# A change to a kernel

A Trainium2 kernel in Tile. Each change is traced through the code before it is run; then its result is given, and at the end why.

## The inputs

From the reference program:

~~~python
D_MODEL = 1024
BATCH = 1
SEQ = 1024
DEPTH = 2
GDN_HEADS = 4
GDN_DK = 128
GDN_DV = 128
GDN_CHUNK = 64
CONV_K = 4
MLA_HEADS = 8
MLA_Q_LORA = 384
MLA_KV_LORA = 256
MLA_NOPE = 128
MLA_ROPE = 64
MLA_DV = 128
ROPE_THETA = 10000.0
Q_BLOCK = 128
LRU_WIDTH = 512
LRU_BLOCKS = 8
LRU_BW = LRU_WIDTH // LRU_BLOCKS
RG_C = 8.0
RMS_EPS = 1e-6
L2_EPS = 1e-6
GDN_WIDTH = GDN_HEADS * GDN_DV
MLA_WIDTH = MLA_HEADS * MLA_DV
MIX_WIDTH = GDN_WIDTH + MLA_WIDTH + LRU_WIDTH
MLA_QK = MLA_NOPE + MLA_ROPE
IN_SPLITS = (GDN_HEADS * GDN_DK, GDN_HEADS * GDN_DK, GDN_WIDTH, GDN_HEADS, GDN_HEADS, GDN_WIDTH,
             MLA_Q_LORA, MLA_KV_LORA, MLA_ROPE, MLA_WIDTH,
             LRU_WIDTH, LRU_WIDTH)
IN_WIDTH = sum(IN_SPLITS)
kernel_name = "hybrid_gdn_mla_rglru_parallel_heads"
~~~

The reference program's inputs, by name, type and shape:

~~~text
x: float32 [1, 1024, 1024]
norm_gain: float32 [2, 1024]
w_in: float32 [2, 1024, 4808]
gdn_conv_w: float32 [2, 4, 1536]
gdn_a_log: float32 [2, 4]
gdn_dt_bias: float32 [2, 4]
gdn_out_norm: float32 [2, 128]
mla_q_norm: float32 [2, 384]
mla_w_uq: float32 [2, 384, 1536]
mla_kv_norm: float32 [2, 256]
mla_w_ukv: float32 [2, 256, 2048]
lru_conv_w: float32 [2, 4, 512]
lru_conv_b: float32 [2, 512]
lru_w_r: float32 [2, 8, 64, 64]
lru_b_r: float32 [2, 512]
lru_w_i: float32 [2, 8, 64, 64]
lru_b_i: float32 [2, 512]
lru_a_param: float32 [2, 512]
w_out: float32 [2, 2048, 1024]
final_norm: float32 [1024]
~~~

## The kernel

This version passes the check below. Parts that the changes do not touch are left out, as marked.

~~~python
import itertools
from contextlib import contextmanager
import numpy as np
import concourse.bass as bass
import concourse.tile as tile
from concourse import mybir
F32 = mybir.dt.float32
F32R = mybir.dt.float32r
AF = mybir.ActivationFunctionType
ALU = mybir.AluOpType
AX = mybir.AxisListType
T = 1024
DM = 1024
L = 2
H2 = 512
EPS = 1e-6
BIG = 1.0e30
C_NG = 0
C_GCONV = 8
C_LCONV = C_GCONV + 48
C_LCB = C_LCONV + 16
C_LBR = C_LCB + 4
C_LBI = C_LBR + 4
C_LAP = C_LBI + 4
C_QN = C_LAP + 4
C_KVN = C_QN + 3
C_ON = C_KVN + 2
C_ALOG = C_ON + 1
C_DTB = C_ALOG + 4
C_FN = C_DTB + 4
NPAR = C_FN + 8
K_ID = 0
K_U = 128
K_H0 = 256
K_H1 = 384
K_MA = 512
K_MT = 640
K_MZ = 768
K_CAUS = 896
K_ONE = 1024
NCON = 1152
MT_MISC = 0
MT_Q = 1
MT_K = 5
MT_V = 9
MT_GZ = 13
MT_MZ = 17
MT_LX = 25
MT_LZ = 29
MT_MQ = 33
MT_MKV = 36
NMT = 38
class Trunk:
    LOW = 20000
    PROJ = 0
    def __init__(self, tc, i, o):
        self.tc, self.nc, self.i, self.o = tc, tc.nc, i, o
    @contextmanager
    def prio(self, d):
        self.tc.cur_priority += d
        yield
        self.tc.cur_priority -= d
    def big(self):
        return self.pb.tile([128, T], F32, name="pbig", tag="pbig")
    def bank(self, tag):
        return self.ps.tile([128, H2], F32, name="ps" + tag, tag=tag)
    def act(self, out, in_, func, **kw):
        self.nc.scalar.activation(out, in_, func, **kw)
    def stt(self, out, in0, s, in1, op0, op1):
        self.nc.vector.scalar_tensor_tensor(out, in0, s, in1, op0, op1)
    def tt(self, out, a, b, op):
        self.nc.vector.tensor_tensor(out, a, b, op)
    def gts(self, out, a, s):
        self.nc.gpsimd.tensor_scalar(out, a, s, 1.0, ALU.mult, ALU.mult)
    def load_w(self, src, nk, cols):
        nc = self.nc
        n = nk * cols
        st = self.pw.tile([128, self.wn], F32, name="wst", tag="wst")
        nc.sync.dma_start(st[:, :n], src.rearrange("p k c -> p (k c)"))
        hi = self.pw.tile([128, self.wn], F32R, name="whi", tag="whi")
        lo = self.pw.tile([128, self.wn], F32R, name="wlo", tag="wlo")
        with self.prio(-self.LOW):
            if self.wn == 512:
                nc.scalar.copy(hi[:, :n], st[:, :n])
            else:
                nc.vector.tensor_copy(hi[:, :n], st[:, :n])
            nc.gpsimd.tensor_tensor(lo[:, :n], st[:, :n], hi[:, :n].bitcast(F32), ALU.subtract)
        return (hi[:, :n].rearrange("p (k c) -> p k c", k=nk),
                lo[:, :n].rearrange("p (k c) -> p k c", k=nk))
    def mm3(self, out, pairs):
        nc = self.nc
        n = len(pairs)
        for j, (ah, al, bh, bl) in enumerate(pairs):
            nc.tensor.matmul(out, ah, bh, start=(j == 0), stop=False)
            nc.tensor.matmul(out, ah, bl, start=False, stop=False)
            nc.tensor.matmul(out, al, bh, start=False, stop=(j == n - 1))
    def split(self, hi, lo, x, eng=None):
        self.nc.scalar.copy(hi, x)
        (eng or self.nc.vector).tensor_tensor(lo, x, hi.bitcast(F32), ALU.subtract)
    def in_tile(self, l, m):
        hi, lo = self.load_w(self.i["w_in"][l, m], 8, 128)
        p = self.big()
        with self.prio(self.LOW):
            for n in range(2):
                s = slice(n * H2, (n + 1) * H2)
                self.mm3(p[:, s], [(hi[:, k], lo[:, k], self.hh[k][:, s], self.hl[k][:, s]) for k in range(8)])
        return p
    def conv(self, y, p, w, bias=None):
        if bias is None:
            self.act(y, p, AF.Copy, scale=w[:, 3:4])
        else:
            self.act(y, p, AF.Identity, scale=w[:, 3:4], bias=bias)
        for d in (1, 2, 3):
            self.stt(y[:, d:], p[:, : T - d], w[:, 3 - d : 4 - d], y[:, d:], ALU.mult, ALU.add)
    def silu2(self, out, z):
        self.act(out, z, AF.Tanh, scale=0.5)
        self.stt(out, out, 1.0, z, ALU.add, ALU.mult)
    def c4(self, name):
        return self.pa.tile([128, T], F32, name=name, tag="c4", bufs=4)
    def newton(self, r, x):
        self.tt(x, x, r, ALU.mult)
        self.tt(x, x, r, ALU.mult)
        self.nc.vector.tensor_scalar(x, x, -0.5, 1.5, ALU.mult, ALU.add)
        self.tt(r, r, x, ALU.mult)
    def add_squares(self, alloc, acc, x, eng):
        sq = alloc("sq")
        self.act(sq, x, AF.Square)
        if acc is None:
            return sq
        eng.tensor_tensor(acc, acc, sq, ALU.add)
        return acc
    def rms_bcast(self, alloc, acc, n, ch, tag, fine=False):
        nc = self.nc
        r = alloc("rb")
# ... lines 135 to 145 left out
    def norm_half(self, alloc, xs, acc, n, gain, tag):
        r = self.rms_bcast(alloc, acc, H2, DM, tag)
        s = slice(n * H2, (n + 1) * H2)
        for k in range(8):
            h = alloc("hf")
            self.stt(h, xs[k], gain[:, k : k + 1], r, ALU.mult, ALU.mult)
            self.split(self.hh[k][:, s], self.hl[k][:, s], h)
    def new_h(self):
        self.hh = [self.ph.tile([128, T], F32R, name="h", tag="h") for _ in range(8)]
        self.hl = [self.ph.tile([128, T], F32R, name="h", tag="h") for _ in range(8)]
    def gates(self, l):
# ... lines 157 to 161 left out
        gt = pa.tile([128, 8, 64], F32, name="gt")
# ... lines 163 to 167 left out
        beta = pa.tile([128, 8, 4], F32, name="beta")
        self.act(beta, gt[:, :, 0:4], AF.Tanh, scale=0.5)
        nc.vector.tensor_scalar(beta, beta, 0.5, 0.5, ALU.mult, ALU.add)
        x1 = pa.tile([128, 8, 4], F32, name="x1")
        self.tt(x1, gt[:, :, 32:36], b3(par[:, C_DTB : C_DTB + 4]), ALU.add)
        na = pa.tile([128, 4], F32, name="na")
        self.act(na, par[:, C_ALOG : C_ALOG + 4], AF.Exp)
        sp = pa.tile([128, 8, 4], F32, name="sp")
        self.softplus(sp, x1, "gsp", [128, 8, 4])
        g = pa.tile([128, 8, 4], F32, name="g")
        self.stt(g, sp, -1.0, b3(na), ALU.mult, ALU.mult)
        gf = g.rearrange("p a b -> p (a b)")
        pc = self.bank("pr")
# ... lines 181 to 183 left out
        gs = pa.tile([128, 96], F32, name="gs")
        nc.vector.tensor_copy(gs, pc[:, :96])
        gc = gs[:, 0:32]
        ge = pa.tile([128, 96], F32, name="ge")
        self.act(ge, gs, AF.Exp)
        dec = pa.tile([128, 32], F32, name="dec")
# ... lines 190 to 194 left out
    def softplus(self, out, x, tag, shape):
        t = self.pg.tile(shape, F32, name="spt", tag=tag)
        self.act(t, x, AF.Abs)
        self.act(t, t, AF.Exp, scale=-1.0)
        self.act(t, t, AF.Ln, bias=1.0)
        self.stt(out, x, 0.0, t, ALU.max, ALU.add)
    def gdn_qkv(self, l, pr, kind, hd, P):
# ... lines 202 to 204 left out
        y = pa.tile([128, T], F32, name="kT", tag="kT", bufs=2) if kind == 1 else self.c4("y")
        c0 = C_GCONV + (kind * 4 + h) * 4
        with self.prio(-self.LOW):
# ... lines 208 to 214 left out
            wq = pa.tile([128, 8, 256], F32, name="wq", tag="wq", bufs=2)
# ... lines 216 to 225 left out
    def gdn_new(self):
        return {"kT": [], "vT": [], "wq": [], "ktok": [], "vtok": [], "attn": [], "u": {}, "kd": {},
                "sq": self.pa.tile([128, 8, 2], F32, name="sqk", tag="sqk", bufs=2)}
    def combos(self, q):
        return [(c, 2 * q + c // 2, c % 2, slice(c * 128, c * 128 + 128)) for c in range(4)]
    def gdn_tok(self, pr, P):
        nc, pa = self.nc, self.pa
        sk = pa.tile([128, 16], F32, name="sk", tag="sk", bufs=2)
        for q in range(4):
            for src, dst in (("kT", "ktok"), ("vT", "vtok")):
# ... lines 236 to 238 left out
                kt = pa.tile([128, H2], F32, name=dst, tag="kv2", bufs=8)
                nc.scalar.copy(kt, pk)
                P[dst].append(kt)
                if src == "kT":
                    j = pa.tile([128, 128], F32, name="junk", tag="junk", bufs=1)
                    for c, u, hd, cs in self.combos(q):
                        self.act(j, kt[:, cs], AF.Square, accum_out=sk[:, q * 4 + c : q * 4 + c + 1])
        sm = lambda n: pa.tile([128, 16], F32, name=n, tag=n, bufs=2)
# ... lines 247 to 260 left out
    def gdn_pre(self, pr, P, q):
        nc, pa, con = self.nc, self.pa, self.con
        ea = pa.tile([128, H2], F32, name="ea", tag="w1", bufs=1)
        et = pa.tile([128, H2], F32, name="et", tag="w2", bufs=1)
# ... lines 265 to 281 left out
        a = pa.tile([128, H2], F32, name="a", tag="am", bufs=2)
        for c, u, hd, cs in self.combos(q):
            self.stt(a[:, cs], pk[:, cs], P["nbr2"][:, q * 4 + c : q * 4 + c + 1], ea[:, cs], ALU.mult, ALU.mult)
        nc.sync.dma_start(self.dn[pr][:, q * H2 : (q + 1) * H2], a)
        pq = self.bank("pr")
        for c, u, hd, cs in self.combos(q):
            nc.tensor.matmul(pq[:, cs], P["kT"][hd][:, u * 128 : u * 128 + 128], P["wq"][hd][:, u, 64:192], start=True, stop=True)
        at = pa.tile([128, H2], F32, name="at", tag="attn", bufs=4)
        self.tt(at, pq, et, ALU.mult)
        P["attn"].append(at)
    def blocks(self, dram, b):
        return bass.AP(dram.tensor, dram.offset + b * (32 * 2048 + 32), [[128, 16], [2048, 32], [1, 32]])
    def gdn_inverse(self, pr):
        nc, pa = self.nc, self.pa
        nn = pa.tile([128, 32, 32], F32, name="inv", tag="inv", bufs=1)
        tmp = pa.tile([64, 256], F32, name="itmp", tag="itmp", bufs=1)
        n, nt = nn[0:64], nn[64:128]
        for b in range(4):
            nc.sync.dma_start(n[16 * b : 16 * b + 16], self.blocks(self.dn[pr], b))
        nc.vector.memset(n.rearrange("p i j -> p (i j)")[:, 0::33], 1.0)
        for k in range(1, 31):
# ... lines 303 to 308 left out
        for b in range(4):
            nc.sync.dma_start(self.blocks(self.dn[pr], b), n[16 * b : 16 * b + 16])
            nc.sync.dma_start(self.blocks(self.dz[pr], b), nt[16 * b : 16 * b + 16])
    def gdn_prep(self, pr, P, q):
        nc, pa, con = self.nc, self.pa, self.con
        qs = slice(q * H2, (q + 1) * H2)
        M = pa.tile([128, H2], F32, name="mt", tag="am", bufs=2)
        nc.sync.dma_start(M, self.dn[pr][:, qs])
        TT = pa.tile([128, H2], F32, name="tq", tag="tmat", bufs=1)
        nc.sync.dma_start(TT, self.dz[pr][:, qs])
        bv = pa.tile([128, H2], F32, name="bv", tag="bv", bufs=1)
        bk = pa.tile([128, H2], F32, name="bk", tag="bk", bufs=1)
        kd = pa.tile([128, H2], F32, name="kd", tag="kd", bufs=2)
        for c, u, hd, cs in self.combos(q):
# ... lines 323 to 326 left out
            self.gts(kd[:, cs], P["ktok"][q][:, cs], self.dec[:, gj : gj + 1])
        pz = self.bank("pr")
        for c, u, hd, cs in self.combos(q):
            nc.tensor.matmul(pz[:, cs], M[:, cs], TT[:, cs], start=True, stop=True)
        z = pa.tile([128, H2], F32, name="z", tag="w1", bufs=1)
        q4 = lambda ap: ap.rearrange("p (c j) -> p c j", c=4)
        self.tt(q4(z), q4(pz), con[:, K_MZ : K_MZ + 128].unsqueeze(1).to_broadcast([128, 4, 128]), ALU.mult)
        py = self.bank("pr")
        for c, u, hd, cs in self.combos(q):
            nc.tensor.matmul(py[:, cs], M[:, cs], z[:, cs], start=True, stop=True)
        tf = pa.tile([128, H2], F32, name="tf", tag="w2", bufs=1)
        self.tt(tf, py, TT, ALU.add)
        pw = self.bank("pr")
        for c, u, hd, cs in self.combos(q):
            nc.tensor.matmul(pw[:, cs], bk[:, cs], tf[:, cs], start=True, stop=True)
        for hd in range(2):
            base = P["wq"][hd][:, 2 * q : 2 * q + 2, 0:64]
            dst = bass.AP(base.tensor, base.offset, [list(base.ap[0]), list(base.ap[1]), [192, 2], [1, 64]])
            nc.scalar.copy(dst, pw.rearrange("p (u h c j) -> p u h c j", u=2, h=2, c=2)[:, :, hd])
        pu = self.bank("pr")
        for c, u, hd, cs in self.combos(q):
            nc.tensor.matmul(pu[:, cs], tf[:, cs], bv[:, cs], start=True, stop=True)
        uu = pa.tile([128, H2], F32, name="uu", tag="uu", bufs=2)
        nc.scalar.copy(uu, pu)
        P["u"][q], P["kd"][q] = uu, kd
    def gdn_scan(self, pr, P, q):
        nc, pa = self.nc, self.pa
        if q == 0:
            P["S"] = [pa.tile([128, 128], F32, name="S", tag="S", bufs=4) for _ in range(2)]
# ... lines 356 to 359 left out
        for ul in range(2):
            u = 2 * q + ul
            vn = pa.tile([128, 256], F32, name="vn", tag="vn", bufs=2)
            oq = pa.tile([128, 256], F32, name="qs", tag="qs", bufs=2)
            for par in range(2):
                r0 = 64 * par
                mine, other = slice(r0, r0 + 64), slice(64 - r0, 128 - r0)
                pS = self.bank("sc")
                pD = self.bank("sc")
                hs = [(hd, slice(hd * 128, hd * 128 + 128), u * 4 + 2 * pr + hd) for hd in range(2)]
                for hd, cs, gj in hs:
                    nc.tensor.matmul(pS[:, cs], P["wq"][hd][:, u, 128 * par : 128 * par + 128], S[hd], start=True, stop=True)
                self.tt(vn[mine, :], uu[mine, ul * 256 : ul * 256 + 256], pS[mine, :256], ALU.subtract)
                for hd, cs, gj in hs:
                    cq = slice((ul * 2 + hd) * 128, (ul * 2 + hd) * 128 + 128)
                    nc.tensor.matmul(pD[:, cs], kd[mine, cq], vn[mine, cs], start=True, stop=True)
                for hd, cs, gj in hs:
                    self.stt(S[hd], S[hd], self.egl[:, 32 * par + gj : 32 * par + gj + 1], pD[:, cs], ALU.mult, ALU.add)
                nc.scalar.copy(oq[mine, :], pS[other, 0:256])
            pO = self.bank("pr")
            for hd in range(2):
                cs = slice(hd * 128, hd * 128 + 128)
                cq = slice((ul * 2 + hd) * 128, (ul * 2 + hd) * 128 + 128)
                nc.tensor.matmul(pO[:, cs], P["attn"][q][:, cq], vn[:, cs], start=True, stop=True)
            for hd in range(2):
                cs = slice(hd * 128, hd * 128 + 128)
                cq = slice((ul * 2 + hd) * 128, (ul * 2 + hd) * 128 + 128)
                gj = u * 4 + 2 * pr + hd
                self.stt(o[:, cq], oq[:, cs], self.eg[:, gj : gj + 1], pO[:, cs], ALU.mult, ALU.add)
    def gdn_norm(self, pr, P):
        nc, pa = self.nc, self.pa
        jk = pa.tile([128, 128], F32, name="junk", tag="junk", bufs=1)
        ms = pa.tile([128, 16], F32, name="ms", tag="ms", bufs=2)
# ... lines 393 to 399 left out
        for q in range(4):
            o = P["attn"][q]
            for c, u, hd, cs in self.combos(q):
                self.gts(o[:, cs], o[:, cs], ms[:, 4 * q + c : 4 * q + c + 1])
            pt = self.bank("pr")
            for c, u, hd, cs in self.combos(q):
                j = hd * 256 + (c // 2) * 128
                nc.tensor.transpose(pt[:, j : j + 128], o[:, cs], self.ident)
            gz = pa.tile([128, H2], F32, name="gzh", tag="gzh", bufs=2)
            for hd in range(2):
# ... lines 410 to 413 left out
    def gate_split(self, p, scal, z, oh, ol):
        f = self.pf.tile([128, H2], F32, name="of", tag="of", bufs=2)
        self.stt(f, p, scal, z, ALU.mult, ALU.mult)
        self.split(oh, ol, f, self.nc.gpsimd)
    def gate_tile(self, l, m, dst):
        p = self.in_tile(l, m)
        z = self.c4("z")
        with self.prio(-self.LOW):
            self.silu2(z, p)
        self.nc.sync.dma_start(dst, z)
    def lru_params(self, l):
        nc, par = self.nc, self.par
        c8 = self.pg.tile([128, 4], F32, name="c8")
        n = self.pg.tile([128, 4], F32, name="nlap")
        nc.vector.tensor_scalar(n, par[:, C_LAP : C_LAP + 4], -1.0, None, ALU.mult)
        self.softplus(c8, n, "lsp", [128, 4])
        c8n = self.pg.tile([128, 4], F32, name="c8n")
        nc.vector.tensor_scalar(c8n, c8, -8.0, None, ALU.mult)
        nc.vector.tensor_scalar(c8, c8, 8.0, None, ALU.mult)
        self.c8, self.c8n = c8, c8n
    def lru(self, l):
        nc, pa, par = self.nc, self.pa, self.par
        st, res = [], []
        for m in range(4):
            p = self.in_tile(l, MT_LX + m)
            u = pa.tile([128, T], F32, name="u", tag="lu", bufs=4)
            with self.prio(-self.LOW):
                self.conv(u, p, par[:, C_LCONV + 4 * m : C_LCONV + 4 * m + 4], bias=par[:, C_LCB + m : C_LCB + m + 1])
            uh = pa.tile([128, T], F32R, name="uh", tag="uh", bufs=1)
            ul = pa.tile([128, T], F32R, name="ul", tag="ul", bufs=1)
            self.split(uh, ul, u, nc.gpsimd)
            hi, lo = self.load_w(self.i["w_lru"][l, m], 2, 128)
            gt = []
            for k in range(2):
                t = pa.tile([128, T], F32, name="lg", tag=("lr", "li")[k], bufs=4)
                cb = (C_LBR, C_LBI)[k] + m
                for n in range(2):
                    s = slice(n * H2, (n + 1) * H2)
                    pg = self.bank("sc")
                    self.mm3(pg, [(hi[:, k], lo[:, k], uh[:, s], ul[:, s])])
                    self.act(t[:, s], pg, AF.Sigmoid, bias=par[:, cb : cb + 1])
                gt.append(t)
            r, ii = gt
            self.tt(u, u, ii, ALU.mult)
            th = ii
            self.act(th, r, AF.Tanh, scale=self.c8[:, m : m + 1])
            st.append((u, r, th))
        for m in range(4):
            u, a, th = st[m]
            self.act(a, a, AF.Exp, scale=self.c8n[:, m : m + 1])
            a2 = pa.tile([128, T], F32, name="a2", tag="lt", bufs=2)
            self.act(a2, a, AF.Square)
            self.stt(th, a2, 1.0, th, ALU.add, ALU.mult)
        for m in range(4):
            u, a, th = st[m]
            self.act(th, th, AF.Sqrt)
            self.tt(u, u, th, ALU.mult)
            nc.vector.tensor_tensor_scan(th, a, u, 0.0, ALU.mult, ALU.add)
        for m in range(4):
            p = self.in_tile(l, MT_LZ + m)
            z = pa.tile([128, T], F32, name="lz", tag="lt", bufs=2)
            with self.prio(-self.LOW):
                self.silu2(z, p)
            oh = pa.tile([128, T], F32R, name="oh", tag="lo", bufs=8)
            ol = pa.tile([128, T], F32R, name="ol", tag="lo", bufs=8)
            for n in range(2):
                s = slice(n * H2, (n + 1) * H2)
                self.gate_split(st[m][2][:, s], 0.5, z[:, s], oh[:, s], ol[:, s])
            res.append((oh, ol))
        oa = []
        for h in range(4):
            f = pa.tile([128, T], F32, name="oaf", tag="li", bufs=4)
            nc.sync.dma_start(f, self.oad[h])
            oh = pa.tile([128, T], F32R, name="oah", tag="lu", bufs=4)
            ol = pa.tile([128, T], F32R, name="oal", tag="lr", bufs=4)
            self.split(oh, ol, f, nc.gpsimd)
            oa.append((oh, ol))
        return oa + res
    def lat_q(self, l):
        nc, par = self.nc, self.par
        acc = None
        for m in range(3):
            p = self.in_tile(l, MT_MQ + m)
            f = self.c4("mqf")
            with self.prio(-self.LOW):
                self.act(f, p, AF.Copy, scale=par[:, C_QN + m : C_QN + m + 1])
                nc.sync.dma_start(self.latd[m], f)
                acc = self.add_squares(self.c4, acc, p, nc.gpsimd)
            yield
        pq = self.bank("pr")
        for t in range(8):
            nc.tensor.matmul(pq[:, t : t + 1], acc[:, t * 128 : t * 128 + 128], self.con[:, K_ONE : K_ONE + 1], start=True, stop=True)
        ms = self.pg.tile([128, 8], F32, name="msq")
        sq = self.pg.tile([128, 8], F32, name="scq")
# ... lines 508 to 510 left out
        self.newton(sq, ms)
        nc.vector.tensor_scalar(sq, sq, 192.0 ** -0.5, None, ALU.mult)
        self.scq = sq
    def lat_kv(self, l):
        nc, par = self.nc, self.par
        raw, acc = [], None
        for m in range(2):
            p = self.in_tile(l, MT_MKV + m)
# ... lines 519 to 523 left out
            if m == 0:
                yield
        r = self.rms_bcast(self.c4, acc, T, 256, "pr", fine=True)
        for m in range(2):
            self.stt(raw[m], raw[m], par[:, C_KVN + m : C_KVN + m + 1], r, ALU.mult, ALU.mult)
            nc.sync.dma_start(self.latd[3 + m], raw[m])
        yield
    def split_latents(self):
        nc, lat = self.nc, self.ph
        self.mqs, self.mkvs = [], []
        for m in (3, 4, 0, 1, 2):
            f = lat.tile([128, T], F32, name="latf", tag="h")
            nc.sync.dma_start(f, self.latd[m])
            hi = lat.tile([128, T], F32R, name="lh", tag="h")
            lo = lat.tile([128, T], F32R, name="ll", tag="h")
            self.split(hi, lo, f, nc.gpsimd if m % 2 else None)
            (self.mqs if m < 3 else self.mkvs).append((hi, lo))
        cs = lat.tile([128, T], F32, name="cos", tag="h")
        sn = lat.tile([128, T], F32, name="sin", tag="h")
        nc.sync.dma_start(cs, self.i["rope"][0])
        nc.sync.dma_start(sn, self.i["rope"][1])
        self.cos, self.sin = cs, sn
        kx = lat.tile([128, T], F32, name="kx", tag="h")
        nc.sync.dma_start(kx[0:64], self.krd)
        kp = lat.tile([128, T], F32R, name="kp", tag="h")
        kl = lat.tile([128, T], F32R, name="kl", tag="h")
        for n in range(2):
            s = slice(n * H2, (n + 1) * H2)
            kr = self.rope(kx[0:64, s], 64, s)
            nc.scalar.copy(kp[0:64, s], kr)
            nc.scalar.copy(kp[64:128, s], kr)
            self.tt(kl[0:64, s], kr, kp[0:64, s].bitcast(F32), ALU.subtract)
        self.kp, self.kl = kp, kl
    SWAP = [j ^ 1 for j in range(32)]
    def rope(self, x, n, s):
        nc = self.nc
        w = self.ph.tile([128, 2, H2], F32, name="rw", tag="h")
        sw, rt = w[:n, 0], w[:n, 1]
        nc.vector.stream_shuffle(sw, x, self.SWAP)
        self.tt(rt, x, self.cos[:n, s], ALU.mult)
        nc.gpsimd.tensor_tensor(sw, sw, self.sin[:n, s], ALU.mult)
        nc.gpsimd.tensor_tensor(rt, rt, sw, ALU.add)
        return rt
    def halves(self, tag, bufs):
        return [self.pc.tile([128, H2], F32R, name=tag, tag=tag, bufs=bufs) for _ in range(2)]
    def attn_q_rope(self, l, pr, res):
        nc = self.nc
        hi, lo = self.load_w(self.i["w_uq"][l, 8 + pr], 3, 128)
        res.extend([self.halves("qr", 6), self.halves("qr", 6)])
        for n in range(2):
            s = slice(n * H2, (n + 1) * H2)
            p = self.bank("pj")
            with self.prio(self.PROJ):
                self.mm3(p, [(hi[:, k], lo[:, k], self.mqs[k][0][:, s], self.mqs[k][1][:, s]) for k in range(3)])
            y = self.rope(p, 128, s)
            for hd in range(2):
                src = y[64 * hd : 64 * hd + 64]
                q = res[hd][n]
                nc.scalar.copy(q[0:64], src)
                self.tt(q[64:128], src, q[0:64].bitcast(F32), ALU.subtract)
            yield
    def attn_proj(self, src, w, nk, tag, bufs, res):
        hi, lo = self.load_w(w, nk, 128)
        for n in range(2):
            s = slice(n * H2, (n + 1) * H2)
            h, lw = self.halves(tag, bufs)
            p = self.bank("pj")
            with self.prio(self.PROJ):
                self.mm3(p, [(hi[:, k], lo[:, k], src[k][0][:, s], src[k][1][:, s]) for k in range(nk)])
            with self.prio(-self.LOW):
                self.split(h, lw, p)
            res.append((h, lw))
            yield
    def attn_v(self, l, pr, V):
        hi, lo = self.load_w(self.i["w_uv"][l, pr], 2, 256)
        for b in range(4):
            p = self.bank("pj")
            for a in range(2):
                t = 2 * b + a
                ts = slice(t * 128, t * 128 + 128)
                with self.prio(self.PROJ):
                    self.mm3(p[:, a * 256 : a * 256 + 256],
                             [(self.mkvs[k][0][:, ts], self.mkvs[k][1][:, ts], hi[:, k], lo[:, k]) for k in range(2)])
            vh = self.pc.tile([128, H2], F32R, name="vh", tag="v", bufs=8)
            vl = self.pc.tile([128, H2], F32R, name="vl", tag="v", bufs=8)
            with self.prio(-self.LOW):
                self.split(vh, vl, p)
            V.append((vh, vl))
            yield
    def attn_scores(self, sb, q, qr, k, P):
        nc, pc, con = self.nc, self.pc, self.con
        qh, ql = q[sb]
        for qi in range(4):
            qb = sb * 4 + qi
            qs = slice(qi * 128, qi * 128 + 128)
            w = 128 * (qb + 1)
            pieces = [(0, w)] if w <= H2 else [(0, w // 2), (w // 2, w)]
            n = len(pieces)
            mx = pc.tile([128, 8], F32, name="mx", tag="mx", bufs=6)
            S = []
            for j, (k0, k1) in enumerate(pieces):
                ps = self.pb.tile([128, H2], F32, name="pS", tag="S")
                a = k0
                while a < k1:
                    e = min(k1, (a // H2 + 1) * H2)
                    kh, kl = k[a // H2]
                    ks = slice(a % H2, (e - 1) % H2 + 1)
                    out = ps[:, a - k0 : e - k0]
                    nc.tensor.matmul(out, qh[:, qs], kh[:, ks], start=True, stop=False)
                    nc.tensor.matmul(out, qh[:, qs], kl[:, ks], start=False, stop=False)
                    nc.tensor.matmul(out, ql[:, qs], kh[:, ks], start=False, stop=False)
                    nc.tensor.matmul(out, qr[sb][:, qs], self.kp[:, a:e], start=False, stop=False)
                    nc.tensor.matmul(out, qr[sb][0:64, qs], self.kl[0:64, a:e], start=False, stop=True)
                    a = e
                if j == n - 1:
                    dg = ps[:, k1 - k0 - 128 : k1 - k0]
                    self.tt(dg, dg, con[:, K_CAUS : K_CAUS + 128], ALU.add)
                S.append(ps[:, : k1 - k0])
                nc.vector.tensor_reduce(mx[:, j : j + 1], S[j], AX.X, ALU.max, negate=True)
            sc = self.scq[:, qb : qb + 1]
            if n == 2:
                self.stt(mx[:, 2:3], mx[:, 0:1], mx[:, 1:2], sc, ALU.min, ALU.mult)
            else:
                self.tt(mx[:, 2:3], mx[:, 0:1], sc, ALU.mult)
            pt = self.pp.tile([128, 512 * (sb + 1)], F32, name="P", tag=f"P{2 * (sb + 1)}", bufs=4)
            for j, (k0, k1) in enumerate(pieces):
                self.act(pt[:, k0:k1], S[j], AF.Exp, scale=sc, bias=mx[:, 2:3], accum_out=mx[:, 3 + j : 4 + j])
            if n == 2:
                self.tt(mx[:, 3:4], mx[:, 3:4], mx[:, 4:5], ALU.add)
            nc.vector.reciprocal(mx[:, 5:6], mx[:, 3:4])
            self.gts(pt[:, :w], pt[:, :w], mx[:, 5:6])
            P.append(pt)
            yield
    def attn_out(self, h, sb, P, V, oh, ol):
        nc, pc = self.nc, self.pc
        s = slice(sb * H2, (sb + 1) * H2)
        mz = pc.tile([128, H2], F32, name="mz", tag="mzh", bufs=1)
        nc.sync.dma_start(mz, self.mzd[h][:, s])
        po = self.bank("po")
        nkb = 4 * sb + 4
        for kb in range(nkb):
            q0 = max(0, kb - 4 * sb)
            tp = self.bank("tp")
            for qi in range(q0, 4):
                nc.tensor.transpose(tp[:, qi * 128 : qi * 128 + 128], P[qi][:, kb * 128 : kb * 128 + 128], self.ident)
            th = pc.tile([128, H2], F32R, name="pth", tag="pth", bufs=2)
            tl = pc.tile([128, H2], F32R, name="ptl", tag="ptl", bufs=2)
            w = slice(q0 * 128, H2)
            self.split(th[:, w], tl[:, w], tp[:, w])
            vh, vl = V[kb // 2]
            v0 = (kb % 2) * 256 + (h % 2) * 128
            vs = slice(v0, v0 + 128)
            nc.tensor.matmul(po[:, w], vh[:, vs], th[:, w], start=(kb == 0), stop=False)
            nc.tensor.matmul(po[:, w], vl[:, vs], th[:, w], start=False, stop=False)
            nc.tensor.matmul(po[:, w], vh[:, vs], tl[:, w], start=False, stop=(kb == nkb - 1))
            if kb < nkb - 1:
                yield
        self.gate_split(po, 0.5, mz, oh[:, s], ol[:, s])
    def out_tile(self, hi, lo, ops, n, tag, xt, xin, xout):
        nc = self.nc
        s = slice(n * H2, (n + 1) * H2)
        nc.sync.dma_start(xt, xin[:, s])
        p = self.bank(tag)
        with self.prio(self.OUTP):
            self.mm3(p, [(hi[:, k], lo[:, k], a[:, s], b[:, s]) for k, (a, b) in enumerate(ops)])
        with self.prio(-self.LOW):
            self.tt(xt, p, xt, ALU.add)
        if xout is not None:
            nc.sync.dma_start(xout[:, s], xt)
    def out_proj(self, wsrc, ops, xin, xout, tag):
        for m in range(8):
            hi, lo = self.load_w(wsrc[m], len(ops), 128)
            for n in range(2):
                xt = self.px.tile([128, H2], F32, name="xt", tag="xt")
                self.out_tile(hi, lo, ops, n, tag, xt, xin[m], xout[m])
                yield
    def out_proj_last(self, wsrc, ops, xin, xout, alloc):
        for n in range(2):
            xs, acc = [], None
            for m in range(8):
                hi, lo = self.load_w(wsrc[m], len(ops), 128)
                xt = self.pc.tile([128, H2], F32, name="xk", tag=("q", "qr")[n] if m < 6 else "k", bufs=6 if m < 6 else 8)
                self.out_tile(hi, lo, ops, n, "pj", xt, xin[m], xout and xout[m])
                with self.prio(-self.LOW):
                    acc = self.add_squares(alloc, acc, xt, (self.nc.gpsimd, self.nc.vector)[n])
                xs.append(xt)
            yield n, xs, acc
    def load_par(self, l):
        self.par = self.pg.tile([128, NPAR], F32, name="par", tag="par", bufs=2)
        self.nc.sync.dma_start(self.par, self.i["par"][l])
    def build(self):
        tc, nc, i = self.tc, self.nc, self.i
        PS = bass.MemoryType.PSUM
        DR = bass.MemoryType.DRAM
        sb = lambda name, bufs=1: tc.tile_pool(name=name, bufs=bufs, reuse_waits="tile")
        ps = lambda name, bufs: tc.tile_pool(name=name, bufs=bufs, space=PS, reuse_waits="tile")
        with sb("pk") as pk, sb("pg") as self.pg, sb("pf", 2) as self.pf, sb("ph", 16) as self.ph, \
                tc.tile_pool(name="pd", bufs=1, space=DR) as self.pd:
            self.con = pk.tile([128, NCON], F32, name="con")
            ep = pk.tile([128, 2], F32, name="ep")
# ... lines 724 to 726 left out
            dr = lambda name, p=128, n=T: self.pd.tile([p, n], F32, name=name)
# ... lines 728 to 735 left out
            with sb("p0") as p0, ps("ps0", 2) as self.ps:
                xs = []
                for n in range(2):
                    xs.append([p0.tile([128, H2], F32, name=f"x0_{n}_{k}") for k in range(8)])
                    for k in range(8):
                        nc.sync.dma_start(xs[n][k], i["x"][k][:, n * H2 : (n + 1) * H2])
                    if n == 0:
                        nc.sync.dma_start(self.con, i["con"])
                        self.ident = self.con[:, K_ID : K_ID + 128]
                        self.load_par(0)
                zz = p0.tile([128, H2], F32, name="zz")
# ... lines 747 to 750 left out
                al = lambda name: p0.tile([128, H2], F32, name=name, tag=name, bufs=6)
                for n in range(2):
                    acc = None
                    for k in range(8):
                        acc = self.add_squares(al, acc, xs[n][k], nc.vector)
                    self.norm_half(al, xs[n], acc, n, self.par[:, C_NG : C_NG + 8], "st")
            xin = [i["x"][k] for k in range(8)]
            for l in range(L):
                xd = [[dr(f"x_{l}_{g}_{m}") for m in range(8)] for g in range(5 if l < L - 1 else 4)]
                with sb(f"pw{l}", 2) as self.pw, ps(f"pb{l}", 2) as self.pb, ps(f"ps{l}", 2) as self.ps:
                    self.wn = 1024
                    with sb(f"pa{l}") as self.pa:
                        self.phase_a(l)
                    with sb(f"pl{l}") as self.pa, sb(f"px{l}", 3) as self.px:
                        for _ in self.out_proj(i["w_o1"][l], self.lru(l), xin, xd[0], "pr"):
                            pass
                with sb(f"pp{l}") as self.pp, sb(f"px{l}c", 2) as self.px, sb(f"pw{l}c", 2) as self.pw, \
                        sb(f"pc{l}") as self.pc, ps(f"pb{l}c", 3) as self.pb, ps(f"po{l}c", 1) as self.p1, \
                        ps(f"pj{l}c", 2) as self.pj, ps(f"pt{l}c", 2) as self.pt:
                    self.wn = 512
                    self.phase_c(l, xd)
                xin = xd[-1]
    def phase_a(self, l):
        self.OUTP = self.LOW
        self.onh = self.pg.tile([128, 1], F32, name="onh")
        self.nc.vector.tensor_scalar(self.onh, self.par[:, C_ON : C_ON + 1], 0.5, None, ALU.mult)
        self.gates(l)
        self.lru_params(l)
        def qkv(pr, P):
            for kind in (1, 2, 0):
                for hd in range(2):
                    self.gdn_qkv(l, pr, kind, hd, P)
                    yield
        def gate(ms, dst):
            for m, d in zip(ms, dst):
                self.gate_tile(l, m, d)
                yield
        P = [None, None]
        P[0] = self.gdn_new()
        for _ in qkv(0, P[0]):
            pass
        gz = [gate([MT_GZ + 2 * pr, MT_GZ + 2 * pr + 1], self.gzd[2 * pr : 2 * pr + 2]) for pr in range(2)]
        mz = gate([MT_MZ + h for h in range(8)], self.mzd)
        def fill0():
            yield from gz[0]
            yield from itertools.islice(mz, 8 - self.MZ1)
            P[1] = self.gdn_new()
            yield from qkv(1, P[1])
        def fill1():
            yield from self.lat_kv(l)
            yield from self.lat_q(l)
            yield from gz[1]
            yield from mz
        for pr, fill, n in ((0, fill0(), self.FILL[0]), (1, fill1(), self.FILL[1])):
            def go(k):
                for _ in range(k):
                    next(fill, None)
            Q = P[pr]
            self.gdn_tok(pr, Q)
            go(n[0])
            for q in range(4):
                self.gdn_pre(pr, Q, q)
                go(n[1])
            self.gdn_inverse(pr)
            go(n[2])
            self.gdn_prep(pr, Q, 0)
            go(n[3])
            for q in range(4):
                if q < 3:
                    self.gdn_prep(pr, Q, q + 1)
                self.gdn_scan(pr, Q, q)
                go(n[4])
            self.gdn_norm(pr, Q)
            go(99)
    MZ1 = 4
    FILL = ((1, 1, 2, 0, 1), (1, 0, 3, 0, 2))
    def phase_c(self, l, xd):
        nc, i = self.nc, self.i
        pools = {"tp": self.pt, "pj": self.pj, "po": self.p1}
        self.bank = lambda tag: pools[tag].tile([128, H2], F32, name="ps" + tag, tag=tag)
        self.OUTP = self.PROJ
        self.split_latents()
        al = lambda name: self.pc.tile([128, H2], F32, name=name, **{
            "sq": dict(tag="pth", bufs=2), "rb": dict(tag="mzh", bufs=1), "hf": dict(tag="v", bufs=8)}[name])
        q, k, qr, V, ops = ([[] for _ in range(9)] for _ in range(5))
        def proj_q(h):
            return self.attn_proj(self.mqs, i["w_uq"][l, h], 3, "q", 6, q[h])
        def proj_k(h):
            return self.attn_proj(self.mkvs, i["w_uk"][l, h], 2, "k", 8, k[h])
        def weave(*streams):
            at = sorted(((j + 0.5) / n, a) for a, (g, n) in enumerate(streams) for j in range(n))
            for _, a in at:
                next(streams[a][0], None)
            for g, n in streams:
                for _ in g:
                    pass
        def chain(*gens):
            for g in gens:
                yield from g
        for g in (proj_k(0), self.attn_q_rope(l, 0, qr[0]), proj_q(0)):
            for _ in g:
                pass
        pv, outp = iter(()), iter(())
        for h in range(8):
            pr = h // 2
            ops[h] = tuple(self.pc.tile([128, T], F32R, name="o", tag="ob", bufs=6) for _ in range(2))
            for sb in range(2):
                P = []
                sc = (self.attn_scores(sb, q[h], qr[pr][h % 2], k[h], P), 4)
                if h % 2 == 0 and sb == 0:
                    pj = (chain(self.attn_v(l, pr, V[pr]), proj_k(h + 1)), 6)
                elif h % 2 == 0:
                    if pr:
                        outp = self.out_proj(i["w_o2"][l, pr - 1], ops[h - 2 : h], xd[pr - 1], xd[pr], "pj")
                    pj = (chain(itertools.islice(outp, 8), proj_q(h + 1)), 10 if pr else 2)
                elif sb == 0:
                    pj = (outp, 8)
                elif h < 7:
                    pj = (chain(self.attn_q_rope(l, pr + 1, qr[pr + 1]), proj_q(h + 1), proj_k(h + 1)), 6)
                else:
                    pj = (iter(()), 0)
                weave(sc, (pv, 4 + 4 * (1 - sb)), pj)
                pv = self.attn_out(h, sb, P, V[pr], *ops[h])
        for _ in pv:
            pass
        if l < L - 1:
            self.load_par(l + 1)
            self.new_h()
            for n, xs, acc in self.out_proj_last(i["w_o2"][l, 3], ops[6:8], xd[3], xd[4], al):
                self.norm_half(al, xs, acc, n, self.par[:, C_NG : C_NG + 8], "po")
        else:
            for n, xs, acc in self.out_proj_last(i["w_o2"][l, 3], ops[6:8], xd[3], None, al):
                s = slice(n * H2, (n + 1) * H2)
                r = self.rms_bcast(al, acc, H2, DM, "po")
                for k in range(8):
                    f = al("hf")
                    self.stt(f, xs[k], self.par[:, C_FN + k : C_FN + k + 1], r, ALU.mult, ALU.mult)
                    nc.sync.dma_start(self.o["y"][k][:, s], f)
        del self.bank
def rope_order():
    p = np.empty(64, np.int64)
    p[0::2] = np.arange(32)
    p[1::2] = np.arange(32, 64)
    return p
def constants():
    con = np.zeros((128, NCON), np.float32)
    j, i = np.meshgrid(np.arange(128), np.arange(128), indexing="ij")
    same = (j // 64) == (i // 64)
# ... lines 899 to 907 left out
    inv = (1.0 / (np.float32(10000.0) ** (np.arange(0, 64, 2, dtype=np.float32) / np.float32(64)))).astype(np.float32)
    ang = (np.arange(T, dtype=np.float32)[None, :] * inv[:, None]).astype(np.float32)
    cos, sin = np.cos(ang), np.sin(ang)
    rope = np.zeros((2, 64, T), np.float32)
# ... lines 912 to 914 left out
def kblocks(w, nk, cols):
    a = w.reshape(w.shape[0], nk, 128, w.shape[2] // cols, cols)
    return np.ascontiguousarray(a.transpose(0, 3, 2, 1, 4))
def lay_out(inp):
# ... lines 919 to 927 left out
    par = np.zeros((L, 128, NPAR), np.float32)
    t = lambda v: v.reshape(L, -1, 128).transpose(0, 2, 1)
    par[:, :, C_NG : C_NG + 8] = t(f["norm_gain"])
    par[:, :, C_GCONV : C_GCONV + 48] = f["gdn_conv_w"].reshape(L, 4, 12, 128).transpose(0, 3, 2, 1).reshape(L, 128, 48)
# ... lines 932 to 938 left out
    par[:, :, C_ON : C_ON + 1] = t(f["gdn_out_norm"])
    par[:, :, C_ALOG : C_ALOG + 4] = f["gdn_a_log"][:, None, :]
    par[:, :, C_DTB : C_DTB + 4] = f["gdn_dt_bias"][:, None, :]
    par[:, :, C_FN : C_FN + 8] = f["final_norm"].reshape(8, 128).T[None]
    a["par"] = par
    g = np.zeros((L, 4, 128, 2, 128), np.float32)
    for k, wn in enumerate(("lru_w_r", "lru_w_i")):
        wb = f[wn].reshape(L, 4, 2, 64, 64)
        g[:, :, 0:64, k, 0:64] = wb[:, :, 0]
# ... lines 948 to 956 left out
    wo = f["w_out"]
    a["w_o1"] = kblocks(np.concatenate([wo[:, 0:512], wo[:, 1536:2048]], axis=1), 8, 128)
    a["w_o2"] = np.stack([kblocks(wo[:, 512 + 256 * p : 768 + 256 * p], 2, 128) for p in range(4)], axis=1)
    a["con"], a["rope"] = constants()
    return a
def kernel(**inputs):
    import concourse.bacc as bacc
    from concourse.bass_utils import run_bass_kernel_spmd
    arrays = {"in_" + k: v for k, v in lay_out(inputs).items()}
    nc = bacc.Bacc("TRN2", target_bir_lowering=False, num_devices=1)
    ins = {k[3:]: nc.dram_tensor(k, v.shape, mybir.dt.from_np(v.dtype), kind="ExternalInput").ap() for k, v in arrays.items()}
    out = nc.dram_tensor("out_y", (8, 128, T), F32, kind="ExternalOutput").ap()
    with tile.TileContext(nc) as tc:
        Trunk(tc, ins, {"y": out}).build()
    r = run_bass_kernel_spmd(nc, [arrays], core_ids=[0])
    y = np.asarray(r.results[0]["out_y"]).reshape(DM, T).T
    return np.ascontiguousarray(y).reshape(1, T, DM)
~~~

## The check

Each version is built for the chip and then run in the instruction-level simulator with its race detector on. The run must end, and the outputs must be finite and agree with the reference within bounds. A version can fail by a data race, a semaphore race, a deadlock, NaN or inf, wrong values, a read of memory that it has not written, or a refusal by the build. The simulator fills memory that was never written with NaN and refuses most reads of bytes that still belong to an earlier tile. Tile gives a tile its slot at its first write; tiles of one tag take their slots in the order in which the code first writes them, while other ready work may be reordered; a deadlock over slots is found when the kernel is built.

## Change 1, to the kernel above

~~~diff
--- before.py
+++ after.py
@@ -576,6 +576,7 @@
             with self.prio(self.PROJ):
                 self.mm3(p, [(hi[:, k], lo[:, k], self.mqs[k][0][:, s], self.mqs[k][1][:, s]) for k in range(3)])
             y = self.rope(p, 128, s)
+            yield
             for hd in range(2):
                 src = y[64 * hd : 64 * hd + 64]
                 q = res[hd][n]
@@ -610,9 +611,10 @@
                 self.split(vh, vl, p)
             V.append((vh, vl))
             yield
-    def attn_scores(self, sb, q, qr, k, P):
+    def attn_scores(self, h, sb, q, qr, k, P):
         nc, pc, con = self.nc, self.pc, self.con
         qh, ql = q[sb]
+        qr = qr[h % 2]
         for qi in range(4):
             qb = sb * 4 + qi
             qs = slice(qi * 128, qi * 128 + 128)
@@ -654,29 +656,38 @@
             self.gts(pt[:, :w], pt[:, :w], mx[:, 5:6])
             P.append(pt)
             yield
-    def attn_out(self, h, sb, P, V, oh, ol):
+    def attn_out(self, h, sb, P, V, ops):
         nc, pc = self.nc, self.pc
+        if sb == 0:
+            ops.extend(pc.tile([128, T], F32R, name="o", tag="ob", bufs=6) for _ in range(2))
+        oh, ol = ops
         s = slice(sb * H2, (sb + 1) * H2)
         mz = pc.tile([128, H2], F32, name="mz", tag="mzh", bufs=1)
         nc.sync.dma_start(mz, self.mzd[h][:, s])
         po = self.bank("po")
         nkb = 4 * sb + 4
-        for kb in range(nkb):
-            q0 = max(0, kb - 4 * sb)
-            tp = self.bank("tp")
-            for qi in range(q0, 4):
-                nc.tensor.transpose(tp[:, qi * 128 : qi * 128 + 128], P[qi][:, kb * 128 : kb * 128 + 128], self.ident)
-            th = pc.tile([128, H2], F32R, name="pth", tag="pth", bufs=2)
-            tl = pc.tile([128, H2], F32R, name="ptl", tag="ptl", bufs=2)
-            w = slice(q0 * 128, H2)
-            self.split(th[:, w], tl[:, w], tp[:, w])
-            vh, vl = V[kb // 2]
-            v0 = (kb % 2) * 256 + (h % 2) * 128
-            vs = slice(v0, v0 + 128)
-            nc.tensor.matmul(po[:, w], vh[:, vs], th[:, w], start=(kb == 0), stop=False)
-            nc.tensor.matmul(po[:, w], vl[:, vs], th[:, w], start=False, stop=False)
-            nc.tensor.matmul(po[:, w], vh[:, vs], tl[:, w], start=False, stop=(kb == nkb - 1))
-            if kb < nkb - 1:
+        prev = None
+        for kb in range(nkb + 1):
+            if kb < nkb:
+                q0 = max(0, kb - 4 * sb)
+                tp = self.bank("tp")
+                for qi in range(q0, 4):
+                    nc.tensor.transpose(tp[:, qi * 128 : qi * 128 + 128], P[qi][:, kb * 128 : kb * 128 + 128], self.ident)
+                th = pc.tile([128, H2], F32R, name="pth", tag="pth", bufs=2)
+                tl = pc.tile([128, H2], F32R, name="ptl", tag="ptl", bufs=2)
+                w = slice(q0 * 128, H2)
+                self.split(th[:, w], tl[:, w], tp[:, w])
+                here = (kb, w, th, tl)
+            if prev:
+                j, w, th, tl = prev
+                vh, vl = V[j // 2]
+                v0 = (j % 2) * 256 + (h % 2) * 128
+                vs = slice(v0, v0 + 128)
+                nc.tensor.matmul(po[:, w], vh[:, vs], th[:, w], start=(j == 0), stop=False)
+                nc.tensor.matmul(po[:, w], vl[:, vs], th[:, w], start=False, stop=False)
+                nc.tensor.matmul(po[:, w], vh[:, vs], tl[:, w], start=False, stop=(j == nkb - 1))
+            prev = here
+            if kb < nkb:
                 yield
         self.gate_split(po, 0.5, mz, oh[:, s], ol[:, s])
     def out_tile(self, hi, lo, ops, n, tag, xt, xin, xout):
@@ -690,12 +701,13 @@
             self.tt(xt, p, xt, ALU.add)
         if xout is not None:
             nc.sync.dma_start(xout[:, s], xt)
-    def out_proj(self, wsrc, ops, xin, xout, tag):
+    def out_proj(self, wsrc, ops, h0, xin, xout, tag):
         for m in range(8):
-            hi, lo = self.load_w(wsrc[m], len(ops), 128)
+            blocks = ops[h0 : h0 + 2] if h0 is not None else ops
+            hi, lo = self.load_w(wsrc[m], len(blocks), 128)
             for n in range(2):
                 xt = self.px.tile([128, H2], F32, name="xt", tag="xt")
-                self.out_tile(hi, lo, ops, n, tag, xt, xin[m], xout[m])
+                self.out_tile(hi, lo, blocks, n, tag, xt, xin[m], xout[m])
                 yield
     def out_proj_last(self, wsrc, ops, xin, xout, alloc):
         for n in range(2):
@@ -762,7 +774,7 @@
                     with sb(f"pa{l}") as self.pa:
                         self.phase_a(l)
                     with sb(f"pl{l}") as self.pa, sb(f"px{l}", 3) as self.px:
-                        for _ in self.out_proj(i["w_o1"][l], self.lru(l), xin, xd[0], "pr"):
+                        for _ in self.out_proj(i["w_o1"][l], self.lru(l), None, xin, xd[0], "pr"):
                             pass
                 with sb(f"pp{l}") as self.pp, sb(f"px{l}c", 2) as self.px, sb(f"pw{l}c", 2) as self.pw, \
                         sb(f"pc{l}") as self.pc, ps(f"pb{l}c", 3) as self.pb, ps(f"po{l}c", 1) as self.p1, \
@@ -824,6 +836,7 @@
             go(99)
     MZ1 = 4
     FILL = ((1, 1, 2, 0, 1), (1, 0, 3, 0, 2))
+    LAG = 0.3
     def phase_c(self, l, xd):
         nc, i = self.nc, self.i
         pools = {"tp": self.pt, "pj": self.pj, "po": self.p1}
@@ -832,47 +845,41 @@
         self.split_latents()
         al = lambda name: self.pc.tile([128, H2], F32, name=name, **{
             "sq": dict(tag="pth", bufs=2), "rb": dict(tag="mzh", bufs=1), "hf": dict(tag="v", bufs=8)}[name])
-        q, k, qr, V, ops = ([[] for _ in range(9)] for _ in range(5))
+        q, k, qr, V, ops = ([[] for _ in range(8)] for _ in range(5))
         def proj_q(h):
             return self.attn_proj(self.mqs, i["w_uq"][l, h], 3, "q", 6, q[h])
         def proj_k(h):
             return self.attn_proj(self.mkvs, i["w_uk"][l, h], 2, "k", 8, k[h])
-        def weave(*streams):
-            at = sorted(((j + 0.5) / n, a) for a, (g, n) in enumerate(streams) for j in range(n))
-            for _, a in at:
-                next(streams[a][0], None)
-            for g, n in streams:
-                for _ in g:
-                    pass
-        def chain(*gens):
-            for g in gens:
-                yield from g
+        todo = []
+        def spread(t0, t1, gen, n):
+            todo.extend((t0 + (t1 - t0) * (j + 0.5) / n, len(todo) + j, gen) for j in range(n))
+        D, E = self.LAG, 1.1
         for g in (proj_k(0), self.attn_q_rope(l, 0, qr[0]), proj_q(0)):
             for _ in g:
                 pass
-        pv, outp = iter(()), iter(())
         for h in range(8):
             pr = h // 2
-            ops[h] = tuple(self.pc.tile([128, T], F32R, name="o", tag="ob", bufs=6) for _ in range(2))
             for sb in range(2):
+                s, n = 2 * h + sb, 4 * sb + 5
                 P = []
-                sc = (self.attn_scores(sb, q[h], qr[pr][h % 2], k[h], P), 4)
-                if h % 2 == 0 and sb == 0:
-                    pj = (chain(self.attn_v(l, pr, V[pr]), proj_k(h + 1)), 6)
-                elif h % 2 == 0:
-                    if pr:
-                        outp = self.out_proj(i["w_o2"][l, pr - 1], ops[h - 2 : h], xd[pr - 1], xd[pr], "pj")
-                    pj = (chain(itertools.islice(outp, 8), proj_q(h + 1)), 10 if pr else 2)
-                elif sb == 0:
-                    pj = (outp, 8)
-                elif h < 7:
-                    pj = (chain(self.attn_q_rope(l, pr + 1, qr[pr + 1]), proj_q(h + 1), proj_k(h + 1)), 6)
-                else:
-                    pj = (iter(()), 0)
-                weave(sc, (pv, 4 + 4 * (1 - sb)), pj)
-                pv = self.attn_out(h, sb, P, V[pr], *ops[h])
-        for _ in pv:
-            pass
+                spread(s, s + 1, self.attn_scores(h, sb, q[h], qr[pr], k[h], P), 4)
+                spread(s + 1 + D, s + 1 + E, self.attn_out(h, sb, P, V[pr], ops[h]), n)
+        for pr in range(4):
+            t = 4 * pr
+            spread(t + D + (E - D) * 2 / 9, t + E, self.attn_v(l, pr, V[pr]), 4)
+            spread(t + 0.05, t + 1.5, proj_k(2 * pr + 1), 2)
+            spread(t + 0.05, t + 1.5, proj_q(2 * pr + 1), 2)
+            if pr < 3:
+                spread(t + 3 + D, t + 3.7, self.attn_q_rope(l, pr + 1, qr[pr + 1]), 4)
+                spread(t + 3 + D, t + 3.9, proj_q(2 * pr + 2), 2)
+                spread(t + 3 + D, t + 3.9, proj_k(2 * pr + 2), 2)
+                spread(t + 4 + E, t + 7 + D, self.out_proj(i["w_o2"][l, pr], ops, 2 * pr, xd[pr], xd[pr + 1], "pj"), 16)
+        todo.sort(key=lambda e: e[:2])
+        for _, _, g in todo:
+            next(g, None)
+        for _, _, g in todo:
+            for _ in g:
+                pass
         if l < L - 1:
             self.load_par(l + 1)
             self.new_h()
~~~

### Trace

1. The diff, hunk by hunk.
   - `attn_q_rope`: a `yield` between `self.rope` and the q copies (tags h, qr).
   - `attn_scores`: new `h`; `qr = qr[h % 2]` is looked up at the first `next`.
   - `attn_out`: the "ob" tiles are made inside it. PV of block kb is issued one step after its transposes (tags pth, ptl, tp, po). The tail adds one yield.
   - `out_proj`: `h0`, with `ops` sliced at run time (wst, whi, wlo, xt).
   - `build`: passes `None` as `h0`.
   - `phase_c`: `weave`/`chain` give way to a timed list `todo`. This alters the interleaving of every generator on tags q, k, qr, v, pj, whi, wlo, P2, P4.

2. Emission times, with D=0.3 and E=1.1.
   - Scores of stage s: s+.125, .375, .625, .875.
   - attn_out of stage s: from s+1.3 to s+2.1, in 5 or 9 steps.
   - For pair pr with t=4pr:
     - proj_k(2pr+1) and proj_q(2pr+1): both at t+.4125 and t+1.1375.
     - attn_v: t+.556, .711, .867, 1.022.
     - attn_q_rope: t+3.35, 3.45, 3.55, 3.65.
     - proj_q and proj_k of 2pr+2: t+3.45 and 3.75.
     - out_proj(pr-1): t+1.169 to t+3.231.
   - The sort key is `e[:2]`, so generators are never compared.

3. Does the delayed PV read the right tile?
   - At kb=0 `prev` is None and `here`=(0,...). At kb=1, th1 is written and then PV of j=0 runs with start=True over w=0:512.
   - At the last trip, kb=nkb, only PV runs, with j=nkb-1 and stop=True.
   - Two pth slots: th2 needs th0's slot, whose PV came at step 1. The yields number nkb and the nexts nkb+1, which equals `n = 4*sb+5`.
   - Each index and the accumulation flags hold.

4. Are the score probabilities released in time? P2 and P4 have 4 slots each. Stage s+2 starts at s+2.125. The last transposes of stage s are at s+1.86 (sb=0) or s+1.967 (sb=1), earlier in both cases.

5. Do tags q, k, qr run out?
   - q has 6 halves. q[0] takes 4 and q[1][0] takes 2 at .4125. q[1][1] at 1.1375 needs q[0][0], last read at .875.
   - k has 8: k[0] and k[1] fill it. k[2] at 3.45 reuses k[0], last read at 1.875.
   - qr has 6: pair 1 takes two at 3.45, then at 3.65 reuses the two of head 0, last read at .875 and 1.875.
   - Stage 3 reads q[1][1] and k[1][1], appended at 1.1375, so the list lookups succeed.

6. Is V overwritten early?
   - For t=4, attn_v's third step is at t+.8667, while PV of block 5, the last reader of old V[2], is at t+.8778. The new tile waits for that reader.
   - The reader needs th5 and tl5 (step 5, t+.789) and po, none of which needs the new vh. The wait is harmless on this tag, and `V[pr]` is a separate list per pair, so no name is confused.

7. ob has 6 slots. Heads 2pr-2, 2pr-1 and 2pr fill it. Head 2pr+1 is first written at t+4.02, after out_proj(pr-1) ended at t+3.231. `ops[h0 : h0 + 2]` at t+5.169 sees both lists filled, since head 2pr+1 closes at t+5.056. In h the rope tile rw is one at a time beside 14 held tiles of 16.

8. Weight slots. `sb(f"pw{l}c", 2) as self.pw` gives two slots each to wst, whi and wlo. A generator's hi/lo pair is read by its matmuls up to the last n, so it holds a whi slot from its first step to its last matmul. The old code chained projections, so one issued its matmuls on the weights it had loaded before the next loaded. Now count the holders in pair 0:
   - Startup drains proj_k(0), attn_q_rope(0) and proj_q(0) completely, so nothing is held.
   - At .4125, proj_k(1) writes whi slot 1 and runs its n=0 matmuls. proj_q(1) writes whi slot 2 and runs its n=0 matmuls.
   - At .556, attn_v(0) calls `load_w`, the third whi. It needs the slot of proj_k(1), whose last reader is the n=1 matmul group at 1.1375.

9. Can that n=1 group be scheduled ahead, since other ready work may be reordered?
   - Its output is `p = self.bank("pj")`, a tile of tag pj. In code order the pj tiles are pk0, pq0, v0, v1, v2, v3, pk1, pq1. First writes on one tag follow code order, so pk1 may not be first written before v0.
   - v0's first write is attn_v's matmul, whose moving operand is attn_v's `hi`.
   - The chain: attn_v's whi waits for release of proj_k(1)'s whi; that release waits for the pk1 matmul; pk1 waits for v0 to take its pj slot; v0 waits for attn_v's whi. This is a closed cycle.

10. Could another release break it?
    - The other whi slot belongs to proj_q(1), whose last reader is the pq1 group, also behind v0 in tag pj. wlo has the same two slots.
    - `self.prio(-self.LOW)` moves only priority, which frees no slot. wst is released after the split and does not matter here.
    - No printed line widens whi: the tile has tag "whi" and no `bufs`, so the pool's 2 applies.

11. The same pattern recurs at t+3.45. attn_q_rope holds a slot from 3.35 with its n=1 matmul at 3.55; proj_q takes the second, and proj_k at 3.45 needs a third. The pj tile of proj_k n=0 precedes that of rope n=1. It is a second cycle, met later.

12. Weighing. The data flow of attn_out, ops, V, q, k and qr holds up. The omitted lines lie outside the phase C loop, `rms_bcast` apart, which only runs in the final norms. The earliest fault is the whi/pj cycle in pair 0 of layer 0, built from fixed emission times and two-slot pools, not from a lucky schedule. The forecast is a slot deadlock found while the kernel is built.

Verdict before the run: it deadlocks (chance of passing: 5 in 100).

### Result

The version deadlocked.

~~~text
DeadlockException: Deadlock detected!
Tile mz_5689 (needed by I-5690, InstDMACopy from kernel.py::666) is waiting for a slot of tag 'mzh' of pool 'pc0' (bufs=1); all of that tag's slots are held by mz_5575.
Tile xt_6489 (needed by I-6490, InstDMACopy from kernel.py::696) is waiting for a slot of tag 'xt' (without tag= or offset=, a tile's tag is its name) of pool 'px0c' (bufs=2); all of that tag's slots are held by xt_6419, xt_6430.
Tile whi_5392 (needed by I-5394, InstTensorCopy from kernel.py::84) is waiting for a slot of tag 'whi' (without tag= or offset=, a tile's tag is its name) of pool 'pw0c' (bufs=2); all of that tag's slots are held by whi_5355, whi_5372.
Tile wst_5923 (needed by I-5924, InstDMACopy from kernel.py::79) is waiting for a slot of tag 'wst' (without tag= or offset=, a tile's tag is its name) of pool 'pw0c' (bufs=2); all of that tag's slots are held by wst_5390, wst_5856.
Tile pth_5629 (needed by I-5631, InstTensorCopy from kernel.py::98) is waiting for a slot of tag 'pth' (without tag= or offset=, a tile's tag is its name) of pool 'pc0' (bufs=2); all of that tag's slots are held by pth_5583, pth_5591.
Tile pstp_5692 (needed by I-5693, InstMatmult from kernel.py::675) is waiting for a slot of tag 'tp' of pool 'pt0c' (bufs=2); all of that tag's slots are held by pstp_5626, pstp_5636.
If the tiles on a line above must be live at the same time, raise bufs= for their tag or give some of them another tag.
  line 976, in kernel: with tile.TileContext(nc) as tc:
~~~

## Trying a fix

Steps 8 and 9 found it: whi_5392 is the third weight load, while proj_k(1) and proj_q(1) hold whi_5355 and whi_5372 (bufs=2). Step 11's repeat needs mending too. A repair must finish one projection before the third load; retiming both proj_k spreads does so without added space.

~~~diff
--- before.py
+++ after.py
@@ -868,10 +868,10 @@
             t = 4 * pr
             spread(t + D + (E - D) * 2 / 9, t + E, self.attn_v(l, pr, V[pr]), 4)
-            spread(t + 0.05, t + 1.5, proj_k(2 * pr + 1), 2)
+            spread(t + 0.05, t + 0.5, proj_k(2 * pr + 1), 2)
             spread(t + 0.05, t + 1.5, proj_q(2 * pr + 1), 2)
             if pr < 3:
                 spread(t + 3 + D, t + 3.7, self.attn_q_rope(l, pr + 1, qr[pr + 1]), 4)
                 spread(t + 3 + D, t + 3.9, proj_q(2 * pr + 2), 2)
-                spread(t + 3 + D, t + 3.9, proj_k(2 * pr + 2), 2)
+                spread(t + 3.7, t + 3.95, proj_k(2 * pr + 2), 2)
                 spread(t + 4 + E, t + 7 + D, self.out_proj(i["w_o2"][l, pr], ops, 2 * pr, xd[pr], xd[pr + 1], "pj"), 16)
         todo.sort(key=lambda e: e[:2])
~~~

The first proj_k now runs at t+0.1625 and t+0.3875, before proj_q and attn_v load. The second runs at t+3.7625 and t+3.8875, after attn_q_rope and proj_q issue their last matmuls. At most two weight pairs are held. Old k readers end at t-0.125 and t+1.875, so tag k fits, and the new halves precede the scores at t+4.125. The remaining risk is a hidden cycle around attn_v waiting for PV at t+1.056; none is apparent. Chance of passing: 84 in 100.

The patched version passed the check.

The run confirms that retiming the two `proj_k` spreads lets the kernel build and pass, though the patched version was not run on a chip. It removes the cycle itself. It gives up part of the interleaving: each `proj_k` no longer straddles another projection's span. The try's "must finish one projection" is too strict: a third slot for `whi` and `wlo`, if SBUF has room, would also break the cycle; no run tried it. The second edit mends the recurrence at t+3.45, which the failing run did not report; no run tested either edit alone. No further place shows the slip.

## Why change 1 failed

Rule, as "The check" states it for Tile: tiles of one tag are first written in code order. So, with both slots held, a third `whi` load is safe only when the last matmul of at least one holder does not stand behind the loader's own tiles in the order of `pj`.

Before the change, `weave` had one `pj` stream built by `chain`, so no projection held weights while another loaded.

On a chip. The build stops while the instructions are being ordered, so no program exists and nothing reaches a chip.

The trace in hindsight. Steps 8 and 9 decided it, and the message agrees with their two holders and one waiter on `whi`; it names neither the generators nor tag `pj`, whose part follows from the code.

Step 6 is incomplete: the fourth `attn_v` step at t+1.022 also precedes its old reader at t+1.056. This wait forms no cycle by itself, and the patched version keeps it and passes.

Step 11's second cycle follows from the code but does not show in the message, so no run tested it alone. The patched version lacks it, because `proj_k` loads at t+3.7625, after the last matmuls of rope at t+3.55 and of `proj_q` at t+3.75. Step 10's remark on `wst` holds for the cycle; the `wst` line is likely a consequence. Step 12 is too narrow on `rms_bcast`: `lat_kv` also calls it, in phase A, which changes nothing here. The deciding steps rested on no left-out lines.

To carry over. When a static interleaving of generators is rewritten, count at each step how many generators hold a tile of each small tag, here the two-slot `whi`. Then check whether the step that frees a holder must follow the blocked one in the first-write order of another shared tag, here `pj`.
